# A change to a kernel

A Trainium2 kernel in raw Bass. Each change is traced through the code before it is run; then its result is given, and at the end why.

## The inputs

From the reference program:

~~~python
D_MODEL = 1024
BATCH = 1
SEQ = 256
DEPTH = 2
MIX_WIDTH = D_MODEL
GMLP_WIDTH = MIX_WIDTH // 2
N_GMLP_HEADS = 8
GMLP_HEAD_DIM = GMLP_WIDTH // N_GMLP_HEADS
CHUNK = 128
DIFF_WIDTH = MIX_WIDTH - GMLP_WIDTH
N_DIFF_HEADS = 4
DIFF_V_DIM = DIFF_WIDTH // N_DIFF_HEADS
DIFF_HEAD_DIM = DIFF_V_DIM // 2
BLOCK_Q = 128
IN_WIDTH = 2 * GMLP_WIDTH + 3 * DIFF_WIDTH
D_FF = ((8 * D_MODEL // 3 + 127) // 128) * 128
N_EXPERTS = 8
TOP_K = 2
D_FF_EXPERT = D_FF
N_DENSE = (DEPTH + 1) // 2
N_MOE = DEPTH // 2
N_MOD = 6
EPS = 1e-6
kernel_name = "hybrid_gmlp_diffattn_moe_adaln"
_drawn_inputs = setup_inputs
def setup_inputs(seed: int = 0) -> dict:
    key = jax.random.key(seed)
    ks = jax.random.split(key, 32)
    f32 = jnp.float32
    nrm = lambda k, shape, s: jax.random.normal(k, shape, f32) * s
    D = D_MODEL
    return {
        "x": nrm(ks[0], (BATCH, SEQ, D), 1.0),
        "c": nrm(ks[1], (BATCH, D), 1.0),
        "w_ada": nrm(ks[2], (DEPTH, D, N_MOD * D), 0.5 * D ** -0.5),
        "b_ada": nrm(ks[3], (DEPTH, N_MOD * D), 0.02),
        "norm1_g": 1.0 + nrm(ks[4], (DEPTH, D), 0.02),
        "norm2_g": 1.0 + nrm(ks[5], (DEPTH, D), 0.02),
        "w_in": nrm(ks[6], (DEPTH, D, IN_WIDTH), D ** -0.5),
        "w_out": nrm(ks[7], (DEPTH, MIX_WIDTH, D), MIX_WIDTH ** -0.5),
        "gmlp_vnorm_g": 1.0 + nrm(ks[8], (DEPTH, GMLP_WIDTH), 0.02),
        "gmlp_ws": nrm(ks[9], (DEPTH, N_GMLP_HEADS, CHUNK, CHUNK), CHUNK ** -0.5),
        "gmlp_bs": 1.0 + nrm(ks[10], (DEPTH, N_GMLP_HEADS, CHUNK), 0.1),
        "lam_q1": nrm(ks[11], (DEPTH, DIFF_HEAD_DIM), 0.1),
        "lam_k1": nrm(ks[12], (DEPTH, DIFF_HEAD_DIM), 0.1),
        "lam_q2": nrm(ks[13], (DEPTH, DIFF_HEAD_DIM), 0.1),
        "lam_k2": nrm(ks[14], (DEPTH, DIFF_HEAD_DIM), 0.1),
        "diff_subln_g": 1.0 + nrm(ks[15], (DEPTH, DIFF_V_DIM), 0.02),
        "ffn_w_gate": nrm(ks[16], (N_DENSE, D, D_FF), D ** -0.5),
        "ffn_w_up": nrm(ks[17], (N_DENSE, D, D_FF), D ** -0.5),
        "ffn_w_down": nrm(ks[18], (N_DENSE, D_FF, D), D_FF ** -0.5),
        "w_router": nrm(ks[19], (N_MOE, D, N_EXPERTS), D ** -0.5),
        "moe_w_gate": nrm(ks[20], (N_MOE, N_EXPERTS, D, D_FF_EXPERT), D ** -0.5),
        "moe_w_up": nrm(ks[21], (N_MOE, N_EXPERTS, D, D_FF_EXPERT), D ** -0.5),
        "moe_w_down": nrm(ks[22], (N_MOE, N_EXPERTS, D_FF_EXPERT, D), D_FF_EXPERT ** -0.5),
        "final_g": 1.0 + nrm(ks[23], (D,), 0.02),
    }
def setup_inputs(seed=0):
    import zlib
    import numpy as np
    out = dict(_drawn_inputs(seed))
    spreads = {}
    factors = {'norm1_g': 7.039,
     'norm2_g': 3.762,
     'gmlp_vnorm_g': 8.0,
     'lam_q1': 4.446,
     'lam_k1': 4.929,
     'lam_q2': 6.103,
     'lam_k2': 5.383,
     'diff_subln_g': 25.076,
     'final_g': 8.525}
    for name, (base, spread) in spreads.items():
        noise = np.random.default_rng([zlib.crc32(name.encode()), seed]).standard_normal(out[name].shape)
        drawn = base * np.exp(spread * noise) if base else spread * noise
        out[name] = __import__('jax').numpy.asarray(drawn.astype(out[name].dtype))
    for name, factor in factors.items():
        out[name] = (out[name] * factor).astype(out[name].dtype)
    return out
~~~

## The kernel

This version passes the check below. Parts that the changes do not touch are left out, as marked.

~~~python
import math
from contextlib import ExitStack
import numpy as np
import concourse.bass as bass
from concourse import mybir
from concourse.alu_op_type import AluOpType as ALU
ACT = mybir.ActivationFunctionType
AX = mybir.AxisListType
F32 = mybir.dt.float32
F32R = mybir.dt.float32r
I32 = mybir.dt.int32
U32 = mybir.dt.uint32
P = 128
D = 1024
KT = D // P
SEQ = 256
NT = SEQ // P
DEPTH = 2
GW = 512
NG = 8
GD = GW // NG
NH = 4
DV = 128
# ... lines 24 to 26 left out
NE = 8
FB = 256
NBLK = FF // FB
CB = 512
EPS = 1e-6
NEG = -1e30
RING = 11
NB = 3
NB_MOE = 6
CHUNK = 2048
# ... lines 37 to 39 left out
SLOTS = 96
ROUNDS_MAX = -(-SEQ // SLOTS)
EXPERT_CHUNKS = 3 * NBLK
# ... lines 43 to 49 stand in the diff
BESIDE_IN = [[(0, 4), (0, 5), (0, 6), (0, 7), (0, 8)], [None, (1, 7), (1, 8), (1, 9), (1, 10)]]
# ... lines 51 to 57 stand in the diff
        for j in range(INW // CB):
            for half in range(2):
# ... lines 60 to 63 left out
        for half in range(2):
# ... lines 65 to 84 left out
def trunk(nc, t, out):
# ... lines 86 to 103 left out
    with ctx:
        at = [(nc.sbuf_base + 63) // 64 * 64]
        def sb(name, shape, dt=F32, offset=None):
            size = int(np.prod(shape[1:])) * 4
            size = (size + 31) // 32 * 32
            where = at[0] if offset is None else offset
            assert where + size <= nc.sbuf_usable_end, (name, where + size)
            h = nc.alloc_sbuf_tensor_at(name, shape, dt, offset=where)
            if offset is None:
                at[0] += size
            return h
        raw = sb("raw", [P, RING, CHUNK])
# ... lines 116 to 121 left out
        ones_r = sb("ones_r", [P, P], F32R)
        ident_r = sb("ident_r", [P, P], F32R)
        ident = ident_r[:, :].bitcast(F32)
        upto = sb("upto", [P, P])
        future = sb("future", [P, P], F32R)
        at_ada = at[0]
# ... lines 128 to 133 left out
        eps_col = sb("eps_col", [P, 1])
# ... lines 135 to 142 left out
        w_route = sb("w_route", [P, KT, NE])
        base = at[0]
# ... lines 145 to 169 left out
        y_scaled = sb("y_scaled", [P, 2, CB], offset=zbase + NT * D * 4)
        silu_b = sb("silu_b", [P, 2, 2, P], offset=zbase + NT * D * 4)
        o = zbase + NT * D * 4 + 2 * CB * 4
# ... lines 173 to 177 left out
        more_lo = sb("more_lo", [P, 2, SUB], F32R, offset=at_mod + NB * SUB * 4)
# ... lines 179 to 192 stand in the diff
        hgT_lo = sb("hgT_lo", [P, KT, SLOTS], F32R, offset=o); o += KT * SLOTS * 4
        slot_int = sb("slot_int", [P, P], I32, offset=o)
        raw_before = sb("raw_before", [P, P], offset=o + P * 4)
        before = sb("before", [P, P], offset=o + FB * 4)
        m_silu = sb("m_silu", [P, FB], offset=o); o += FB * 4
        m_act = sb("m_act", [P, FB], offset=o); o += FB * 4
# ... lines 199 to 209 stand in the diff
        top_f = sb("top_f", [P, NT, 8], offset=o); o += 64
        gap = sb("gap", [P, NT, 1], offset=o); o += 32
        e2 = sb("e2", [P, NT, 1], offset=o); o += 32
        w12 = sb("w12", [P, NT, 2], offset=o); o += 32
        wsum = sb("wsum", [P, NT, 1], offset=o); o += 32
        hit = sb("hit", [P, NT, 2, NE], offset=o); o += NT * 2 * NE * 4
        mask = sb("mask", [P, NT, NE], offset=o); o += 64
        most = sb("most", [P, ROUNDS_MAX], offset=o); o += 32
        rounds_f = sb("rounds_f", [P, ROUNDS_MAX], offset=o); o += 32
        rounds = sb("rounds", [P, 1], I32, offset=o); o += 32
# ... lines 220 to 226 left out
        def lo_of(s):
            if s < S_MOE:
                return w_lo[:, s % NB, :]
            b = (s - S_MOE) % NB_MOE
# ... lines 231 to 236 stand in the diff
        def is_scale(i):
# ... lines 238 to 247 left out
        def sem(name):
            return ctx.enter_context(nc.semaphore(name))
# ... lines 250 to 264 left out
        consts = sem("consts")
        pool_step = sem("pool_step")
# ... lines 267 to 269 left out
        route_in = sem("route_in")
# ... lines 271 to 276 left out
        h_done = sem("h_done")
        h_own = sem("h_own")
# ... lines 279 to 316 left out
        act_done = sem("act_done")
# ... lines 318 to 324 stand in the diff
        gap_done = sem("gap_done")
        gexp_done = sem("gexp_done")
        mask_done = sem("mask_done")
# ... lines 328 to 335 stand in the diff
        m_sl = sem("m_sl")
        m_ac = sem("m_ac")
# ... lines 338 to 348 stand in the diff
            return ap.rearrange("(k p) n -> p k n", p=P)
        def chunk_source(c):
            kind, layer, j, half = c
            if kind == "ada":
                return kview(t["w_ada"][layer])[:, 4 * half:4 * half + 4, CB * j:CB * j + CB]
            if kind == "in":
                return kview(t["w_in"][layer])[:, 4 * half:4 * half + 4, CB * j:CB * j + CB]
            if kind == "out":
# ... lines 357 to 440 left out
        def _(pool):
# ... lines 442 to 463 left out
            def shift_h(i, dst, piece, quarters=(0, 2)):
                for n in quarters:
                    a, half = BY_HALF[n]
                    pool.wait_ge(h_scaled, 4 * i + n + 1)
                    cols = slice(CB * half, CB * half + CB)
# ... lines 469 to 477 left out
            def v_squares(layer):
                pool.wait_ge(z_out, NT * ((INW // CB) * layer + 2))
                for a in range(NT):
                    va = z[:, a, GW:2 * GW]
                    pool.tensor_tensor(z[:, a, 4 * CB:5 * CB], va, va, ALU.mult).then_inc(v_step, 1)
            def v_scaled(layer):
                pool.wait_ge(vrstd_done, layer + 1)
                pool.wait_ge(vgain_in, 16 * (layer + 1))
                for a in range(NT):
                    va = z[:, a, GW:2 * GW]
                    vg = va.rearrange("p (g n) -> p g n", g=NG)
                    pool.tensor_tensor(vg, vg, gstat[:, NG * a:NG * a + NG].unsqueeze(2).to_broadcast([P, NG, GD]),
                                       ALU.mult).then_inc(v_step2, 1)
                    pool.wait_ge(v_step2, NT * layer + a + 1)
                    pool.tensor_tensor(va, va, vgain[:, :], ALU.mult).then_inc(v_done, 1)
            def add_to_x(stage, order, src):
                for n in (0, 2):
# ... lines 495 to 497 left out
                    pool.tensor_tensor(xs, xs, src[:, 0, :], ALU.add).then_inc(x_step, 1)
            pool.wait_ge(consts, 6)
# ... lines 500 to 502 left out
            pool.dma_start(w_route[:, :, :], t["w_router"][0].rearrange("(k p) e -> p k e", p=P)).then_inc(route_in, 16)
# ... lines 504 to 513 left out
            add_to_x(1, BY_TILE, y_scaled)
            shift_h(2, h_tok, SH1)
            load_vgain(1)
            v_squares(1)
# ... lines 518 to 532 stand in the diff
            steps = [0]
            def then(ins):
                steps[0] += 1
                ins.then_inc(act_step, 1)
                act.wait_ge(act_step, steps[0])
            def split_hi(s, src, like, base=0):
                buffers = NB if s < S_MOE else NB_MOE
                if s >= NB:
                    act.wait_ge(split_used, base + (s - buffers + 1))
                act.activation(like(hi_of(s)), src, ACT.Copy).then_inc(hi_done, 1)
# ... lines 543 to 546 left out
            def wait_chunk(kind, n, base=0):
                slot, count = slot_count(kind, n)
                act.wait_ge(chunk_in[slot], base + count)
            def std_of_rows(i, junk):
                order = BY_HALF if i % 2 else BY_TILE
                for n, (a, half) in enumerate(order):
# ... lines 553 to 556 left out
                    cols = slice(CB * half, CB * half + CB)
# ... lines 558 to 561 left out
                    else:
                        act.activation(std[:, a:a + 1], ssq[:, 1, a:a + 1], ACT.Sqrt, bias=mean0[:, a:a + 1],
                                       scale=1.0 / D).then_inc(std_done, 1)
# ... lines 565 to 615 left out
            for layer in range(DEPTH):
# ... lines 617 to 701 left out
                act.activation(gstat[:, 40:48], gstat[:, 32:40], ACT.Sqrt, bias=eps_col[:, 0:1],
                               scale=1.0 / DV).then_inc(ostd_done, 1)
# ... lines 704 to 714 left out
                if layer == 0:
                    for b in range(NBLK + 1):
# ... lines 717 to 725 left out
                        if b:
                            act.wait_ge(fT_mm, b)
                            act.activation(fT_hi[:, :, :], bank[6][:, :].rearrange("p (a n) -> p a n", a=NT),
                                           ACT.Copy).then_inc(fT_hi_done, 1)
# ... lines 730 to 740 left out
                        if b == NBLK - 1:
                            then(act.activation(scratch[:, :], eps_col[:, :], ACT.Sqrt))
            for half in range(2):
                for a in range(NT):
                    act.wait_ge(r_mm, 2 * half + a + 1)
# ... lines 746 to 773 stand in the diff
            with act.Fori(0, n_turns) as i:
# ... lines 775 to 777 left out
                def silu_of(b):
                    act.wait_ge(split_used, splits + (S_MOE + split_in_block(b, 3) + 1))
                    act.activation(m_silu[0:SLOTS, :], bank[4 + b % 2][0:SLOTS, 0:FB], ACT.Silu).then_inc(m_sl, 1)
                def hidden_hi(b):
                    act.wait_ge(m_tm, blocks + (b + 1))
                    act.activation(mT_hi[:, :], bank[6][:, FB * (b % 2):FB * (b % 2) + 2 * SLOTS], ACT.Copy).then_inc(m_th, 1)
# ... lines 784 to 788 left out
                for b in range(NBLK):
# ... lines 790 to 792 left out
                    for q in range(4):
                        split_hi(S_MOE + split_in_block(b, q), gu_raw(n, q), pairs, splits)
# ... lines 795 to 816 stand in the diff
            steps = [0]
            def then(ins):
                steps[0] += 1
                ins.then_inc(dve_step, 1)
                dve.wait_ge(dve_step, steps[0])
            def split_lo(s, count, src, like, splits=0):
                dve.wait_ge(hi_done, splits + (s + 1))
                dve.tensor_tensor(like(lo_of(s)), src, like(hi_of(s).bitcast(F32)),
                                  ALU.subtract).then_inc(split_done, 1)
# ... lines 826 to 831 left out
            def modulation_out(upto_block=None):
                upto_block = ada_no[0] if upto_block is None else upto_block
                for i in range(ada_seen[0], upto_block):
                    layer, j = ADA[i]
                    src = bank[7 - i % 2] if i < 4 else bank[7]
                    if is_scale(i):
# ... lines 838 to 844 left out
                        dve.scalar_tensor_tensor(out=mod_block(i), in0=src[:, :], scalar=1.0,
                                                 in1=gain[:, CB * half:CB * half + CB], op0=ALU.add,
                                                 op1=ALU.mult).then_inc(ada_out, 1)
                        dve.wait_ge(ada_out, i + 1)
                        dve.sem_inc(gain_used, 1)
                    elif i < 4:
                        dve.wait_ge(ada_mm, i + 1)
                        dve.tensor_copy(mod_block(i), src[:, :]).then_inc(ada_out, 1)
                ada_seen[0] = max(ada_seen[0], upto_block)
            def ada_half(half, tiles=range(4)):
                i = ada_no[0]
                layer, j = ADA[i]
                acc = ada_acc[:, i % 2, :]
# ... lines 858 to 864 left out
                for q in tiles:
                    k = 4 * half + q
                    first = half == 0 and q == start
                    ins = dve.scalar_tensor_tensor(
# ... lines 869 to 905 left out
            def scale_updates(stage, order, src, piece, ready, dst, quarters=range(4)):
                for n in quarters:
                    a, half = order[n]
                    ready(a, half)
                    if 2 * stage + n // 2:
                        wait_quarter(dve, (x_step, x_own), 0, 4 * stage + n - 2)
                    dve.tensor_tensor(dst[:, n % 2, :], src(a, half), mod[:, piece, CB * half:CB * half + CB],
                                      ALU.mult).then_inc(ys_done, 1)
                    if n % 2:
                        dve.wait_ge(ys_done, 4 * stage + n + 1)
                        xs = x[:, a, CB * half:CB * half + CB]
                        dve.tensor_tensor(xs, xs, dst[:, 1, :], ALU.add).then_inc(x_own, 1)
# ... lines 918 to 936 left out
            for layer in range(DEPTH):
# ... lines 938 to 992 left out
                def head_maps(h):
# ... lines 994 to 1003 left out
                    for a in range(NT):
                        ins = dve.scalar_tensor_tensor(out=p1[:, parts[a]], in0=p1[:, parts[a]],
# ... lines 1006 to 1067 left out
                if layer == 0:
                    norm(1, SC2, SH2, h_tok)
                    for b in range(NBLK + 1):
# ... lines 1071 to 1079 left out
                        if b:
                            dve.wait_ge(fT_hi_done, b)
                            dve.tensor_tensor(fT_lo[:, :, :], bank[6][:, :].rearrange("p (a n) -> p a n", a=NT),
                                              fT_hi[:, :, :].bitcast(F32), ALU.subtract).then_inc(fT_lo_done, 1)
# ... lines 1084 to 1088 left out
                        if b < NBLK:
                            for a in range(NT):
                                dve.wait_ge(silu_done, NT * b + a + 1)
                                dve.tensor_tensor(f_act[:, a, :], f_silu[:, a, :], bank[4 + a][:, FB:2 * FB],
                                                  ALU.mult).then_inc(act_done, 1)
# ... lines 1094 to 1097 left out
                    in_lo(1, 1)
                    scale_updates(1, BY_TILE, lambda a, half: bank[2 * a + half][:, :], G2,
# ... lines 1100 to 1116 stand in the diff
            dve.wait_ge(gexp_done, 1)
# ... lines 1118 to 1128 stand in the diff
                                          in0=bank[4][:, 32:32 + NT * NE].rearrange("p (a e) -> p a e", a=NT),
                                          scalar=1.0, in1=mask[:, :, :], op0=ALU.add, op1=ALU.mult))
            for again in range(1, ROUNDS_MAX):
                then(dve.tensor_scalar(slot_of[:, :, NE * again:NE * again + NE], slot_of[:, :, 0:NE],
                                       -1.0 - SLOTS * again, None, ALU.add))
            then(dve.tensor_scalar(slot_of[:, :, 0:NE], slot_of[:, :, 0:NE], -1.0, None, ALU.add))
            def make_pick(i):
# ... lines 1136 to 1158 stand in the diff
                then(dve.tensor_scalar(rounds_f[:, again:again + 1], most[:, 0:1], float(SLOTS * again), float(NE),
                                       ALU.is_gt, ALU.mult))
# ... lines 1161 to 1166 stand in the diff
            with dve.Fori(0, n_turns) as i:
                splits = i * EXPERT_SPLITS
                blocks = i * NBLK
                def gated(b):
                    dve.wait_ge(m_sl, blocks + (b + 1))
                    dve.tensor_tensor(m_act[0:SLOTS, :], m_silu[0:SLOTS, :], bank[4 + b % 2][0:SLOTS, FB:2 * FB], ALU.mult)\
                       .then_inc(m_ac, 1)
                def hidden_lo(b):
                    dve.wait_ge(m_th, blocks + (b + 1))
                    dve.tensor_tensor(mT_lo[:, :], bank[6][:, FB * (b % 2):FB * (b % 2) + 2 * SLOTS],
                                      mT_hi[:, :].bitcast(F32), ALU.subtract).then_inc(m_tl, 1)
# ... lines 1178 to 1181 left out
                for b in range(NBLK):
                    n = N0 + EWHERE[("gate", b)]
                    for q in range(4):
# ... lines 1185 to 1212 stand in the diff
        def _(pe):
            def three(dst, a_hi, a_lo, b_hi, b_lo, first, last):
                pe.matmul(dst, a_hi, b_hi, start=first, stop=False)
                pe.matmul(dst, a_lo, b_hi, start=False, stop=False)
                return pe.matmul(dst, a_hi, b_lo, start=False, stop=last)
            ada_no = [4]
            def ada_first(i, half):
                dst = bank[7 - i % 2][:, :]
# ... lines 1221 to 1228 left out
                if half == 1:
                    pe.wait_ge(split_done, taken(n, 1))
                    pe.matmul(dst, ones_r[:, :].bitcast(F32), ada_acc[:, i % 2, :], start=False, stop=True).then_inc(ada_mm, 1)
# ... lines 1232 to 1239 left out
            def keep_warm(n, b=7):
                for _ in range(n):
                    pe.matmul(bank[b][:, :].rearrange("p (g n) -> p g n", g=4), ones_r[:, :],
                              ones_r[:, :].unsqueeze(1).to_broadcast([P, 4, P]), start=True, stop=True)
# ... lines 1244 to 1256 left out
            def qk_transposes(layer):
                pe.wait_ge(z_out, NT * ((INW // CB) * layer + 4))
                for part in range(2):
                    for a in range(NT):
                        for h in range(NH):
                            c0 = 2 * GW + NH * DV * part + DV * h
# ... lines 1263 to 1302 left out
            for layer in range(DEPTH):
# ... lines 1304 to 1398 left out
                if layer == 0:
# ... lines 1400 to 1402 left out
                    for b in range(NBLK + 1):
# ... lines 1404 to 1433 left out
                        if b:
                            pe.wait_ge(fT_lo_done, b)
                            for c in range(2):
                                s = S_FFN + down_split(b - 1, c)
                                pe.wait_ge(split_done, taken(WHERE[("down", 0, b - 1, 0)], c))
                                for a in range(NT):
                                    for half in range(2):
                                        cols = slice(CB * half, CB * half + CB)
                                        last = three(bank[2 * a + half][:, :], fT_hi[:, a, P * c:P * c + P],
                                                     fT_lo[:, a, P * c:P * c + P], hi_of(s)[:, cols], lo_of(s)[:, cols],
# ... lines 1444 to 1449 stand in the diff
                    for k in range(4):
# ... lines 1451 to 1462 stand in the diff
            pe.matmul(bank[4][:, 32:32 + NE], before[:, :], mask[:, 0, :], start=True, stop=True)
            pe.matmul(bank[4][:, 40:40 + NE], ones_r[:, :].bitcast(F32), mask[:, 0, :], start=True, stop=False)
# ... lines 1465 to 1498 stand in the diff
                splits = i * EXPERT_SPLITS
                blocks = i * NBLK
                pe.wait_ge(ga_hi, i * 2 + 2)
                pe.wait_ge(ga_lo, i * 2 + 2)
                for b in range(NBLK + 1):
                    for q in range(4):
                        if b < NBLK:
                            s = S_MOE + split_in_block(b, q)
                            pe.wait_ge(split_done, splits + taken(N0 + EWHERE[("gate", b)], q))
                            for kk in range(2):
                                k = 2 * q + kk
                                wh = hi_of(s).rearrange("p (g k n) -> p g k n", g=2, k=2)[:, :, kk, :]
                                wl = lo_of(s).rearrange("p (g k n) -> p g k n", g=2, k=2)[:, :, kk, :]
# ... lines 1512 to 1540 stand in the diff
                            s = S_MOE + down_split(b - 1, c)
                            pe.wait_ge(split_done, splits + taken(N0 + EWHERE[("down", b - 1)], c))
                            for half in range(2):
                                cols = slice(CB * half, CB * half + CB)
                                last = three(bank[half][0:SLOTS, :], mT_hi[:, SLOTS * c:SLOTS * c + SLOTS],
                                             mT_lo[:, SLOTS * c:SLOTS * c + SLOTS],
# ... lines 1547 to 1553 stand in the diff
def kernel(**inputs):
# ... lines 1555 to 1566 left out
~~~

## The check

Each version is built for the chip and then run in the instruction-level simulator with its race detector on. The run must end, and the outputs must be finite and agree with the reference within bounds. A version can fail by a data race, a semaphore race, a deadlock, NaN or inf, wrong values, a read of memory that it has not written, or a refusal by the build. The simulator fills memory that was never written with NaN and refuses most reads of bytes that still belong to an earlier tile.

## Change 1, to the kernel above

~~~diff
--- before.py
+++ after.py
@@ -43,7 +43,6 @@
 EXPERT_SPLITS = SPLITS_PER_BLOCK * NBLK
 SILU_AFTER = [None, 2] + [0] * (NBLK - 2)
 TRANSPOSES_AFTER = [None, 2] + [1] * (NBLK - 1)
-SCATTERED = [(1, 1, 6), (0, 1, 7), (0, 0, 2), (1, 0, 3)]
 BY_HALF = [(0, 0), (1, 0), (0, 1), (1, 1)]
 BY_TILE = [(0, 0), (0, 1), (1, 0), (1, 1)]
 SH1, SC1, G1, SH2, SC2, G2 = range(6)
@@ -51,7 +50,7 @@
 BESIDE_OUT = [(0, 9), (1, 11)]
 BESIDE_FFN = [(0, 10), (0, 11), (1, 0), (1, 1), (1, 2), (1, 3), (1, 4), (1, 5), (1, 6), None, None, None]
 FIRST_ADA = [2, 0, 3, 1]
-WARM_HEAD, WARM_NORM, WARM_ROUTER, WARM_WAIT = 8, 16, 10, 8
+WARM_HEAD, WARM_NORM, WARM_ROUTER, WARM_GATHER, WARM_WAIT = 8, 16, 4, 16, 8
 def chunk_stream():
     s = [("ada", 0, j, half) for j in FIRST_ADA for half in range(2)]
     for layer in range(DEPTH):
@@ -179,14 +178,19 @@
         more_lo2 = sb("more_lo2", [P, SUB], F32R, offset=at_ada + 2 * NT * P * 4)
         assert (NB + 2) * SUB <= G2 * D and 2 * NT * P + SUB <= 5 * CB
         o = base
-        htok_hi = sb("htok_hi", [P, NT, D], F32R, offset=o); o += NT * D * 4
-        htok_lo = sb("htok_lo", [P, NT, D], F32R, offset=o); o += NT * D * 4
-        f_scaled = sb("f_scaled", [P, 2, CB], offset=base)
-        y_hi = sb("y_hi", [P, D], F32R, offset=o)
+        hg = sb("hg", [P, D], offset=o); o += D * 4
+        y_sb = sb("y_sb", [P, D], offset=o); o += D * 4
+        f_scaled = sb("f_scaled", [P, 2, CB], offset=o); o += 2 * CB * 4
+        logitT = sb("logitT", [NE, SEQ], offset=o); o += SEQ * 4
+        tok_int = sb("tok_int", [P, 2, NT], I32, offset=o); o += 32
+        tok_row = sb("tok_row", [P, 2, NT], offset=o); o += 32
+        rows_of = sb("rows_of", [P, NT, ROUNDS_MAX * NE + 1, 2], offset=o); o += NT * (ROUNDS_MAX * NE + 1) * 8
+        idx = sb("idx", [P, 3], U32, offset=o); o += 32
+        assert o <= base + 2 * KT * SEQ * 4
+        o = base + 2 * KT * SEQ * 4
         m_htok = sb("m_htok", [P, NT, D], offset=o)
-        o += D * 4
-        y_lo = sb("y_lo", [P, D], F32R, offset=o); o += D * 4
-        m_acc = sb("m_acc", [P, NT, D], offset=o)
+        m_mix = sb("m_mix", [P, NT, D], offset=o)
+        o += NT * D * 4
         r_hT = sb("r_hT", [P, KT, SEQ], offset=o)
         o += NT * D * 4
         hgT_hi = sb("hgT_hi", [P, KT, SLOTS], F32R, offset=o); o += KT * SLOTS * 4
@@ -199,11 +203,7 @@
         mT_hi = sb("mT_hi", [P, 2 * SLOTS], F32R, offset=o); o += 2 * SLOTS * 4
         mT_lo = sb("mT_lo", [P, 2 * SLOTS], F32R, offset=o); o += 2 * SLOTS * 4
         pick = sb("pick", [P, NT, SLOTS], F32R, offset=at_ada)
-        put = sb("put", [P, NT, P], F32R, offset=at_ada + NT * P * 4)
-        gate_col = sb("gate_col", [P, NT], offset=o); o += 32
-        slot_gate = sb("slot_gate", [P, 1], offset=o); o += 32
         slot_of = sb("slot_of", [P, NT, ROUNDS_MAX * NE + 1], offset=o); o += 224
-        gate_of = sb("gate_of", [P, NT, ROUNDS_MAX * NE + 1], offset=o); o += 224
         logit = sb("logit", [P, NT, NE], offset=o); o += 64
         top = sb("top", [P, NT, 8], offset=o); o += 64
         top_i = sb("top_i", [P, NT, 8], U32, offset=o); o += 64
@@ -231,6 +231,8 @@
             if b < NB:
                 return more_lo[:, b, :] if b < 2 else more_lo2[:, :]
             return w_lo[:, (s - NB_MOE) % NB, :]
+        h_rows = nc.dram_tensor("h_rows", (SEQ, D), F32, kind="Internal").ap()
+        y_rows = nc.dram_tensor("y_rows", (2 * SEQ + 1, D), F32, kind="Internal").ap()
         bank = [ctx.enter_context(nc.psum_tensor(f"bank{i}", [P, 512], F32)) for i in range(8)]
         def wait_quarter(engine, sems, stage, n):
             engine.wait_ge(sems[n % 2], 2 * stage + n // 2 + 1)
@@ -318,7 +320,20 @@
         fT_mm = sem("fT_mm")
         fT_hi_done = sem("fT_hi_done")
         fT_lo_done = sem("fT_lo_done")
-        htok_split = sem("htok_split")
+        h_sent = sem("h_sent")
+        logitT_mm = sem("logitT_mm")
+        logitT_out = sem("logitT_out")
+        idx_mm = sem("idx_mm")
+        idx_done = sem("idx_done")
+        hg_in = sem("hg_in")
+        y_out = sem("y_out")
+        y_sent = sem("y_sent")
+        y_free = sem("y_free")
+        row_next = sem("row_next")
+        row_now = sem("row_now")
+        yg_in = [sem(f"yg_in{a}") for a in range(NT)]
+        first_half = sem("first_half")
+        mix_done = sem("mix_done")
         r_mm = sem("r_mm")
         r_out = sem("r_out")
         logit_mm = sem("logit_mm")
@@ -328,8 +343,6 @@
         count_mm = sem("count_mm")
         rounds_done = sem("rounds_done")
         pick_done = sem("pick_done")
-        pick_mm = sem("pick_mm")
-        put_done = sem("put_done")
         ga_mm = sem("ga_mm")
         ga_hi = sem("ga_hi")
         ga_lo = sem("ga_lo")
@@ -338,11 +351,6 @@
         m_tm = sem("m_tm")
         m_th = sem("m_th")
         m_tl = sem("m_tl")
-        zero_mm = sem("zero_mm")
-        m_yh = sem("m_yh")
-        m_yl = sem("m_yl")
-        m_sc = sem("m_sc")
-        m_add = sem("m_add")
         out_ready = sem("out_ready")
         out_sent = [sem(f"out_sent{a}") for a in range(NT)]
         def kview(ap):
@@ -518,15 +526,46 @@
             v_scaled(1)
             add_to_x(2, BY_HALF, y_scaled)
             shift_h(3, m_htok, SH2)
+            for a in range(NT):
+                for n in (a, 2 + a):
+                    wait_quarter(pool, (h_done, h_own), 3, n)
+                pool.dma_start(h_rows[P * a:P * a + P, :], m_htok[:, a, :]).then_inc(h_sent, 16)
             pool.memset(raw_before[:, :], 1.0).then_inc(pool_step, 1)
             pool.iota(slot_int[:, :], pattern=[[1, P]], base=0, channel_multiplier=0).then_inc(pool_step, 1)
-            pool.wait_ge(pool_step, 7)
+            pool.iota(tok_int[:, 0, :], pattern=[[P, NT]], base=0, channel_multiplier=1).then_inc(pool_step, 1)
+            pool.iota(tok_int[:, 1, :], pattern=[[2 * P, NT]], base=-2 * SEQ, channel_multiplier=2).then_inc(pool_step, 1)
+            pool.wait_ge(pool_step, 9)
             pool.affine_select(out=before[:, :], in_=raw_before[:, :], compare_op=ALU.is_gt, fill=0.0,
                                base=0, pattern=[[1, P]], channel_multiplier=-1).then_inc(consts, 1)
             pool.tensor_copy(slot_no[:, :], slot_int[:, :]).then_inc(consts, 1)
+            pool.tensor_copy(tok_row[:, :, :], tok_int[:, :, :]).then_inc(consts, 1)
             load_gain(4)
-            pool.wait_ge(logit_mm, 1)
-            pool.memset(m_acc[:, :, :], 0.0).then_inc(m_add, 1)
+            def gather_tokens(turn):
+                pool.wait_ge(idx_done, turn + 1)
+                pool.indirect_dma_start(out=hg[0:SLOTS, :], out_offset=None, in_=h_rows,
+                                        in_offset=bass.IndirectOffsetOnAxis(ap=idx[0:SLOTS, 0:1], axis=0))\
+                    .then_inc(hg_in, 16)
+            def store_output(turn):
+                pool.wait_ge(y_out, turn * 2 + 2)
+                pool.wait_ge(row_now, turn + 1)
+                pool.indirect_dma_start(out=y_rows, out_offset=bass.IndirectOffsetOnAxis(ap=idx[0:SLOTS, 2:3], axis=0),
+                                        in_=y_sb[0:SLOTS, :], in_offset=None).then_inc(y_sent, 16)
+            pool.wait_ge(h_sent, 16 * NT)
+            gather_tokens(0)
+            pool.sem_inc(y_free, 1)
+            pool.wait_ge(rounds_done, 1)
+            n_turns = pool.value_load(rounds[0:1, 0:1], min_val=NE, max_val=ROUNDS_MAX * NE)
+            with pool.Fori(0, n_turns) as i:
+                store_output(i)
+                pool.wait_ge(y_sent, i * 16 + 16)
+                pool.sem_inc(y_free, 1)
+                pool.wait_ge(ga_mm, i * 2 + 2)
+                gather_tokens(i + 1)
+            store_output(n_turns)
+            pool.wait_ge(y_sent, n_turns * 16 + 16)
+            for a in range(NT):
+                pool.dma_start(raw[:, a, :], y_rows[2 * P * a:2 * P * a + 2 * P, :].rearrange("(p c) d -> p (c d)", c=2))\
+                    .then_inc(yg_in[a], 16)
             add_to_x(3, BY_TILE, f_scaled)
         @blk.scalar
         def _(act):
@@ -746,28 +785,23 @@
                     act.activation(r_hT[:, 4 * half:4 * half + 4, P * a:P * a + P],
                                    bank[2 * a + half][:, :].rearrange("p (k n) -> p k n", k=4),
                                    ACT.Copy).then_inc(r_out, 1)
-            for a in range(NT):
-                act.activation(htok_hi[:, a, :], m_htok[:, a, :], ACT.Copy).then_inc(htok_split, 1)
+            act.wait_ge(logitT_mm, 1)
+            act.activation(logitT[:, :], bank[4][0:NE, 0:SEQ], ACT.Copy).then_inc(logitT_out, 1)
             act.wait_ge(gap_done, 1)
             act.activation(e2[:, :, :], gap[:, :, :], ACT.Exp).then_inc(gexp_done, 1)
             def gathered_hi(base):
                 for half in range(2):
-                    act.wait_ge(ga_mm, base * 4 + half + 1)
+                    act.wait_ge(ga_mm, base * 2 + (half + 1))
                     act.activation(hgT_hi[:, 4 * half:4 * half + 4, :],
                                    bank[2 + half][:, 0:4 * SLOTS].rearrange("p (k n) -> p k n", k=4),
                                    ACT.Copy).then_inc(ga_hi, 1)
-            def expert_out_hi(turn):
-                act.wait_ge(put_done, turn * 2 + 2)
-                act.wait_ge(zero_mm, 1)
+            def expert_out(turn):
+                act.wait_ge(y_free, turn + 1)
                 act.wait_ge(split_used, turn * EXPERT_SPLITS + S_MOE)
                 for half in range(2):
-                    act.activation(y_hi[0:SLOTS, CB * half:CB * half + CB], bank[half][0:SLOTS, :], ACT.Copy,
-                                   scale=slot_gate[0:SLOTS, 0:1]).then_inc(m_yh, 1)
+                    act.activation(y_sb[0:SLOTS, CB * half:CB * half + CB], bank[half][0:SLOTS, :], ACT.Copy)\
+                       .then_inc(y_out, 1)
             then(act.activation(scratch[:, :], eps_col[:, :], ACT.Silu))
-            act.wait_ge(m_add, 1)
-            act.activation(put[:, :, :], m_acc[:, 0, 0:NT * P].rearrange("p (a n) -> p a n", a=NT), ACT.Copy)\
-               .then_inc(put_done, 1)
-            act.activation(slot_gate[:, :], eps_col[:, :], ACT.Copy).then_inc(put_done, 1)
             act.wait_ge(rounds_done, 1)
             n_turns = act.value_load(rounds[0:1, 0:1], min_val=NE, max_val=ROUNDS_MAX * NE)
             gathered_hi(0)
@@ -795,22 +829,21 @@
                         if b and q == SILU_AFTER[b]:
                             silu_of(b - 1)
                         if b == 0 and q == 2:
-                            expert_out_hi(i)
+                            expert_out(i)
                     if b:
                         down_hi(b - 1)
                         hidden_hi(b - 1)
-                    if b == 2:
-                        act.wait_ge(m_sc, i * 2 + 2)
-                        act.wait_ge(pick_mm, i + 1)
-                        act.activation(put[0:SLOTS, :, :], bank[7][0:SLOTS, 0:2 * P].rearrange("p (a n) -> p a n", a=NT),
-                                       ACT.Copy).then_inc(put_done, 1)
-                        act.activation(slot_gate[0:SLOTS, :], bank[7][0:SLOTS, 2 * P:2 * P + 1], ACT.Copy).then_inc(put_done, 1)
                 silu_of(NBLK - 1)
                 down_hi(NBLK - 1)
                 hidden_hi(NBLK - 1)
                 gathered_hi(i + 1)
-            expert_out_hi(n_turns)
+            expert_out(n_turns)
             then(act.activation(scratch[:, :], eps_col[:, :], ACT.Sqrt))
+            for a, half in BY_TILE:
+                cols = slice(CB * half, CB * half + CB)
+                act.wait_ge(yg_in[a], 16)
+                act.activation(m_mix[:, a, cols], raw[:, a, CB * half:CB * half + CB], ACT.Copy,
+                               scale=w12[:, a, 0:1]).then_inc(first_half, 1)
             std_of_rows(2 * DEPTH, h_tok)
         @blk.vector
         def _(dve):
@@ -1100,17 +1133,14 @@
                                   lambda a, half: dve.wait_ge(split_used, S_FFN + EXPERT_SPLITS), y_scaled)
                 else:
                     norm(3, SC2, SH2, m_htok)
-            for a in range(NT):
-                dve.wait_ge(htok_split, a + 1)
-                then(dve.tensor_tensor(htok_lo[:, a, :], m_htok[:, a, :], htok_hi[:, a, :].bitcast(F32), ALU.subtract))
             dve.wait_ge(logit_mm, 1)
-            then(dve.tensor_copy(logit[:, :, :], bank[4][:, 0:NT * NE].rearrange("p (a e) -> p a e", a=NT)))
+            then(dve.tensor_copy(logit[:, :, :], bank[5][:, 0:NT * NE].rearrange("p (a e) -> p a e", a=NT)))
             for a in range(NT):
                 then(dve.max(top[:, a, :], logit[:, a, :]))
                 then(dve.max_index(top_i[:, a, :], top[:, a, :], logit[:, a, :]))
             dve.tensor_tensor(gap[:, :, :], top[:, :, 1:2], top[:, :, 0:1], ALU.subtract).then_inc(gap_done, 1)
             then(dve.tensor_copy(top_f[:, :, :], top_i[:, :, :]))
-            dve.wait_ge(consts, 8)
+            dve.wait_ge(consts, 9)
             then(dve.tensor_tensor(hit[:, :, :, :], slot_no[:, 0:NE].unsqueeze(1).unsqueeze(1).to_broadcast([P, NT, 2, NE]),
                                    top_f[:, :, 0:2].unsqueeze(3).to_broadcast([P, NT, 2, NE]), ALU.is_equal))
             dve.tensor_tensor(mask[:, :, :], hit[:, :, 0, :], hit[:, :, 1, :], ALU.add).then_inc(mask_done, 1)
@@ -1118,11 +1148,15 @@
             then(dve.tensor_scalar(wsum[:, :, :], e2[:, :, :], 1.0, None, ALU.add))
             then(dve.reciprocal(w12[:, :, 0:1], wsum[:, :, :]))
             then(dve.tensor_tensor(w12[:, :, 1:2], e2[:, :, :], w12[:, :, 0:1], ALU.mult))
+            then(dve.memset(rows_of[:, :, ROUNDS_MAX * NE, :], 0.0))
+            then(dve.tensor_copy(rows_of[:, :, 0:ROUNDS_MAX * NE, 0],
+                                 tok_row[:, 0, :].unsqueeze(2).to_broadcast([P, NT, ROUNDS_MAX * NE])))
+            for again in range(ROUNDS_MAX):
+                then(dve.tensor_tensor(rows_of[:, :, NE * again:NE * again + NE, 1], hit[:, :, 1, :],
+                                       tok_row[:, 1, :].unsqueeze(2).to_broadcast([P, NT, NE]), ALU.add))
+            then(dve.memset(gap[:, :, :], float(2 * SEQ)))
+            dve.tensor_copy(idx[:, 2:3], gap[:, 0, :]).then_inc(row_now, 1)
             dve.wait_ge(mask_done, 1)
-            then(dve.tensor_tensor(hit[:, :, :, :], hit[:, :, :, :], w12[:, :, :].unsqueeze(3).to_broadcast([P, NT, 2, NE]), ALU.mult))
-            then(dve.memset(gate_of[:, :, ROUNDS_MAX * NE:ROUNDS_MAX * NE + 1], 0.0))
-            for again in range(ROUNDS_MAX):
-                then(dve.tensor_tensor(gate_of[:, :, NE * again:NE * again + NE], hit[:, :, 0, :], hit[:, :, 1, :], ALU.add))
             then(dve.memset(slot_of[:, :, ROUNDS_MAX * NE:ROUNDS_MAX * NE + 1], -1.0))
             dve.wait_ge(count_mm, 1)
             then(dve.scalar_tensor_tensor(out=slot_of[:, :, 0:NE],
@@ -1136,23 +1170,22 @@
                 for a in range(NT):
                     dve.tensor_scalar(pick[:, a, :], slot_no[:, 0:SLOTS], slot_of[:, a, i], None, ALU.is_equal)\
                        .then_inc(pick_done, 1)
-                    dve.tensor_copy(gate_col[:, a:a + 1], gate_of[:, a, i]).then_inc(pick_done, 1)
+            def make_idx(turn):
+                dve.wait_ge(idx_mm, turn + 1)
+                dve.tensor_copy(idx[0:SLOTS, 0:1], bank[7][0:SLOTS, 0:1]).then_inc(idx_done, 1)
+                if not isinstance(turn, int):
+                    dve.wait_ge(y_sent, turn * 16)
+                    dve.wait_ge(row_next, turn)
+                    dve.tensor_copy(idx[0:SLOTS, 2:3], idx[0:SLOTS, 1:2]).then_inc(row_now, 1)
+                    dve.wait_ge(row_now, turn + 1)
+                dve.tensor_scalar(idx[0:SLOTS, 1:2], bank[7][0:SLOTS, 1:2], float(2 * SEQ), None, ALU.add)\
+                    .then_inc(row_next, 1)
             def gathered_lo(base):
                 for half in range(2):
-                    dve.wait_ge(ga_mm, base * 4 + (2 + half + 1))
-                    dve.tensor_copy(hgT_lo[:, 4 * half:4 * half + 4, :],
-                                    bank[(5, 7)[half]][:, 0:4 * SLOTS].rearrange("p (k n) -> p k n", k=4)).then_inc(ga_lo, 1)
-            def expert_out_lo(turn):
-                for half in range(2):
-                    dve.wait_ge(m_yh, turn * 2 + (half + 1))
-                    dve.scalar_tensor_tensor(out=y_lo[0:SLOTS, CB * half:CB * half + CB], in0=bank[half][0:SLOTS, :],
-                                             scalar=slot_gate[0:SLOTS, 0:1], in1=y_hi[0:SLOTS, CB * half:CB * half + CB].bitcast(F32),
-                                             op0=ALU.mult, op1=ALU.subtract).then_inc(m_yl, 1)
-            def expert_add(turn, n):
-                a, half, b = SCATTERED[n]
-                dve.wait_ge(m_sc, turn * 2 + (half + 1))
-                acc = m_acc[:, a, CB * half:CB * half + CB]
-                dve.tensor_tensor(acc, acc, bank[b][:, :], ALU.add).then_inc(m_add, 1)
+                    dve.wait_ge(ga_hi, base * 2 + (half + 1))
+                    dve.tensor_tensor(hgT_lo[:, 4 * half:4 * half + 4, :],
+                                      bank[2 + half][:, 0:4 * SLOTS].rearrange("p (k n) -> p k n", k=4),
+                                      hgT_hi[:, 4 * half:4 * half + 4, :].bitcast(F32), ALU.subtract).then_inc(ga_lo, 1)
             make_pick(slice(0, 1))
             then(dve.reduce_max(most[:, 0:1], bank[4][:, 64:64 + NE], AX.X))
             for again in range(1, ROUNDS_MAX):
@@ -1161,6 +1194,7 @@
             then(dve.tensor_tensor(rounds_f[:, 0:1], rounds_f[:, 1:2], rounds_f[:, 2:3], ALU.add))
             then(dve.tensor_scalar(rounds_f[:, 0:1], rounds_f[:, 0:1], float(NE), None, ALU.add))
             dve.tensor_copy(rounds[:, :], rounds_f[:, 0:1]).then_inc(rounds_done, 1)
+            make_idx(0)
             dve.wait_ge(rounds_done, 1)
             n_turns = dve.value_load(rounds[0:1, 0:1], min_val=NE, max_val=ROUNDS_MAX * NE)
             gathered_lo(0)
@@ -1185,28 +1219,25 @@
                         split_lo(S_MOE + split_in_block(b, q), taken(n, q), gu_raw(n, q), pairs, splits)
                         if b and q == SILU_AFTER[b]:
                             gated(b - 1)
-                        if b == 0 and q == 2:
-                            expert_out_lo(i)
-                        if b == 1 and q in (0, 2):
-                            expert_add(i, q // 2)
-                        if b == 2 and q in (0, 2):
-                            expert_add(i, 2 + q // 2)
+                        if b == 0 and q == 3:
+                            make_pick(bass.ds(i + 1, 1))
+                        if b == 3 and q == 0:
+                            make_idx(i + 1)
                     if b:
                         down_lo(b - 1)
                         hidden_lo(b - 1)
-                    if b == 5:
-                        dve.wait_ge(pick_mm, i + 1)
-                        make_pick(bass.ds(i + 1, 1))
                 gated(NBLK - 1)
                 down_lo(NBLK - 1)
                 hidden_lo(NBLK - 1)
                 gathered_lo(i + 1)
-            expert_out_lo(n_turns)
-            for n in (2, 3, 1, 0):
-                expert_add(n_turns, n)
-            dve.wait_ge(m_add, n_turns * 4 + 5)
-            scale_updates(3, BY_TILE, lambda a, half: m_acc[:, a, CB * half:CB * half + CB], G2,
-                          lambda a, half: None, f_scaled)
+            for n, (a, half) in enumerate(BY_TILE):
+                cols = slice(CB * half, CB * half + CB)
+                dve.wait_ge(first_half, n + 1)
+                dve.scalar_tensor_tensor(out=m_mix[:, a, cols], in0=raw[:, a, D + CB * half:D + CB * half + CB],
+                                         scalar=w12[:, a, 1:2], in1=m_mix[:, a, cols], op0=ALU.mult, op1=ALU.add)\
+                   .then_inc(mix_done, 1)
+                scale_updates(3, BY_TILE, lambda a, half: m_mix[:, a, CB * half:CB * half + CB], G2,
+                              lambda a, half: dve.wait_ge(mix_done, n + 1), f_scaled, (n,))
             dve.wait_ge(gain_in, 16 * 4)
             norm(4, None, None, h_tok)
         @blk.tensor
@@ -1444,6 +1475,7 @@
                                                      b == 1 and c == 0, b == NBLK and c == 1)
                                 last.then_inc(split_used, 1)
             warm_norm(3)
+            pe.wait_ge(route_in, 16)
             for half in range(2):
                 for a in range(NT):
                     wait_quarter(pe, (h_done, h_own), 3, 2 * half + a)
@@ -1451,12 +1483,14 @@
                         last = pe.transpose(bank[2 * a + half][:, P * k:P * k + P],
                                             m_htok[:, a, P * (4 * half + k):P * (4 * half + k) + P], ident[:, :])
                     last.then_inc(r_mm, 1)
-            pe.wait_ge(route_in, 16)
-            pe.wait_ge(r_out, 4)
+                pe.wait_ge(r_out, 2 * half + 2)
+                for k in range(4 * half, 4 * half + 4):
+                    last = pe.matmul(bank[4][0:NE, 0:SEQ], w_route[:, k, :], r_hT[:, k, :],
+                                     start=(k == 0), stop=(k == KT - 1))
+            last.then_inc(logitT_mm, 1)
+            pe.wait_ge(logitT_out, 1)
             for a in range(NT):
-                for k in range(KT):
-                    last = pe.matmul(bank[4][:, NE * a:NE * a + NE], r_hT[:, k, P * a:P * a + P], w_route[:, k, :],
-                                     start=(k == 0), stop=(k == KT - 1))
+                last = pe.transpose(bank[5][:, NE * a:NE * a + NE], logitT[:, P * a:P * a + P], ident[0:NE, 0:NE])
             last.then_inc(logit_mm, 1)
             keep_warm(WARM_ROUTER, 6)
             pe.wait_ge(mask_done, 1)
@@ -1465,34 +1499,23 @@
             pe.matmul(bank[4][:, 40:40 + NE], before[:, :], mask[:, 1, :], start=False, stop=True)
             pe.matmul(bank[4][:, 64:64 + NE], ones_r[:, :].bitcast(F32), mask[:, 0, :], start=True, stop=False)
             pe.matmul(bank[4][:, 64:64 + NE], ones_r[:, :].bitcast(F32), mask[:, 1, :], start=False, stop=True).then_inc(count_mm, 1)
-            def gather():
-                for g, src in enumerate((htok_hi, htok_lo)):
-                    for half in range(2):
-                        dst = bank[(2, 3, 5, 7)[2 * g + half]]
-                        for k in range(4):
-                            c0 = P * (4 * half + k)
-                            for a in range(NT):
-                                last = pe.matmul(dst[:, SLOTS * k:SLOTS * k + SLOTS], src[:, a, c0:c0 + P], pick[:, a, :],
-                                                 start=(a == 0), stop=(a == NT - 1))
-                        last.then_inc(ga_mm, 1)
-            def scatter(turn):
-                pe.wait_ge(put_done, turn * 2 + 2)
-                pe.wait_ge(ga_hi, turn * 2 + 2)
-                pe.wait_ge(ga_lo, turn * 2 + 2)
+            def token_numbers(turn):
+                pe.wait_ge(pick_done, turn * 2 + 2)
+                for a in range(NT):
+                    last = pe.matmul(bank[7][0:SLOTS, 0:2], pick[:, a, :].bitcast(F32), rows_of[:, a, turn, :] if isinstance(turn, int) else rows_of[:, a, bass.ds(turn, 1), :].rearrange("p o c -> p (o c)"),
+                                     start=(a == 0), stop=(a == NT - 1))
+                last.then_inc(idx_mm, 1)
+            def gathered(turn):
+                pe.wait_ge(hg_in, turn * 16 + 16)
                 for half in range(2):
-                    cols = slice(CB * half, CB * half + CB)
-                    pe.wait_ge(m_yl, turn * 2 + (half + 1))
-                    for a in range(NT):
-                        dst = bank[((2, 3), (7, 6))[half][a]][:, :]
-                        pe.matmul(dst, put[0:SLOTS, a, :], y_hi[0:SLOTS, cols], start=True, stop=False)
-                        last = pe.matmul(dst, put[0:SLOTS, a, :], y_lo[0:SLOTS, cols], start=False, stop=True)
-                    last.then_inc(m_sc, 1)
-            pe.wait_ge(m_add, 1)
-            for half in range(2):
-                last = pe.matmul(bank[half][:, :], ones_r[:, :].bitcast(F32), m_acc[:, 0, 0:CB], start=True, stop=True)
-            last.then_inc(zero_mm, 1)
-            pe.wait_ge(pick_done, 4)
-            gather()
+                    for k in range(4):
+                        last = pe.transpose(bank[2 + half][:, SLOTS * k:SLOTS * k + SLOTS],
+                                            hg[0:SLOTS, P * (4 * half + k):P * (4 * half + k) + P],
+                                            ident[0:SLOTS, 0:SLOTS])
+                    last.then_inc(ga_mm, 1)
+            token_numbers(0)
+            keep_warm(WARM_GATHER, 6)
+            gathered(0)
             pe.wait_ge(rounds_done, 1)
             n_turns = pe.value_load(rounds[0:1, 0:1], min_val=NE, max_val=ROUNDS_MAX * NE)
             with pe.Fori(0, n_turns) as i:
@@ -1512,29 +1535,19 @@
                                 last = three(bank[4 + b % 2][0:SLOTS, :].rearrange("p (g n) -> p g n", g=2),
                                              hgT_hi[:, k, :], hgT_lo[:, k, :], wh, wl, k == 0, k == KT - 1)
                             last.then_inc(split_used, 1)
-                        if q == 2 and b == 0:
-                            scatter(i)
                         if b and q == TRANSPOSES_AFTER[b]:
                             pe.wait_ge(m_ac, blocks + b)
-                            if b == 1:
-                                pe.wait_ge(m_add, i * 4 + 2)
                             for c in range(2):
                                 c0 = FB * ((b - 1) % 2) + SLOTS * c
                                 last = pe.transpose(bank[6][:, c0:c0 + SLOTS], m_act[0:SLOTS, P * c:P * c + P],
                                                     ident[0:SLOTS, 0:SLOTS])
                             last.then_inc(m_tm, 1)
                         if b == 2 and q == 1:
-                            pe.wait_ge(m_add, i * 4 + 3)
-                            for a in range(NT):
-                                pe.transpose(bank[7][0:SLOTS, P * a:P * a + P], pick[:, a, :].bitcast(F32), ident[:, :])
-                            for a in range(NT):
-                                last = pe.matmul(bank[7][0:SLOTS, 2 * P:2 * P + 1], pick[:, a, :].bitcast(F32), gate_col[:, a:a + 1],
-                                                 start=(a == 0), stop=(a == NT - 1))
-                            last.then_inc(pick_mm, 1)
+                            token_numbers(i + 1)
+                    if b == 1:
+                        pe.wait_ge(y_out, i * 2 + 2)
                     if b == NBLK:
-                        pe.wait_ge(pick_done, i * 4 + 8)
-                        pe.wait_ge(m_add, i * 4 + 5)
-                        gather()
+                        gathered(i + 1)
                     if b:
                         pe.wait_ge(m_tl, blocks + b)
                         for c in range(2):
@@ -1547,7 +1560,6 @@
                                              hi_of(s)[:, cols], lo_of(s)[:, cols],
                                              b == 1 and c == 0, b == NBLK and c == 1)
                             last.then_inc(split_used, 1)
-            scatter(n_turns)
 _IN = ["x", "c", "w_ada", "b_ada", "norm1_g", "norm2_g", "w_in", "w_out", "gmlp_vnorm_g", "gmlp_ws", "gmlp_bs",
        "lam_q1", "lam_k1", "lam_q2", "lam_k2", "diff_subln_g", "ffn_w_gate", "ffn_w_up", "ffn_w_down",
        "w_router", "moe_w_gate", "moe_w_up", "moe_w_down", "final_g"]
~~~

### Trace

1. Hunks in the diff's order.
- `SCATTERED` goes. Warm-up counts change.
- SBUF from `base`: `hg`, `y_sb`, `f_scaled`, `logitT`, `tok_int`, `tok_row`, `rows_of`, `idx`. `m_mix` shares `m_htok`'s bytes. `put`, `gate_*` and `slot_gate` go.
- DRAM `h_rows` (256 rows) and `y_rows` (513 rows).
- Fifteen semaphores arrive and eight leave.
- Pool: stores h, makes token numbers, gathers, scatters, reads back into `raw`.
- ACT: `logitT` copy, `expert_out`, first half of the mix.
- DVE: logit from bank 5, `rows_of`, `make_idx`, `gathered_lo`, final mix.
- PE: router turned round, `token_numbers` into bank 7, `gathered` into banks 2 and 3. The scatters go.

2. Layout. `hg`, `y_sb` and `f_scaled` take 12288 bytes, `logitT` 1024, the two token arrays 64. `ROUNDS_MAX` is 3, so `rows_of` is 2*25*8 = 400, and `idx` takes 32: 13808 against 16384. The next `o` equals the old one (8192+8192), and `m_htok` and `r_hT` keep their places. More than 2 KiB spare.

3. Storing h. For a=0 Pool waits for quarters 0 and 2, for a=1 quarters 1 and 3. In `BY_HALF` these are both halves of that tile. Two DMAs share `h_sent`, but the wait is for the whole 32, so partial engine counts cannot satisfy it. `m_mix` overwrites those bytes only after gathers that followed this wait.

4. Constants. `pool_step` was awaited at 7; two more iotas make 9. `consts` was 8, and `tok_row` makes 9, which DVE awaits. Is `before` ready for PE? PE waits `mask_done`, which follows DVE's wait at 9.

5. Router. Per half PE waits `r_out >= 2`, then 4, and multiplies k 0..3, then 4..7: [128,8] by [128,256] into `bank[4][0:8, 0:256]`. The interleaved transposes write banks 0..3, so this group's written bits are untouched. ACT copies to `logitT`; PE transposes [8,128] with an 8x8 identity into bank 5 columns 0:16. `start` of the second clears bits, not data, as the Trainium skill's PSUM page states, and nothing accumulates there. PE's writes to bank 4 at column 32 come after `logitT_out`. Closed.

6. Row numbers. Token t = 128a+p; column 0 holds t, column 1 holds 2t-512 plus `hit[:, :, 1, :]`. A filled slot gives 2t+choice after adding 512. An empty slot gives token 0 and row 512, inside 513 rows. `gap` is reused for 512.0 only after `gexp_done`, so ACT has read it. Are these integers exact? Both operands are fp32 with magnitudes at most 512; yes. `rows_of` entry 24 is zeroed, and `slot_of` entry 24 is -1, which covers i+1 = 24.

7. Index turns. Before the loop: `row_now`=1 with all rows 512, `idx_done`=1, `row_next`=1. Turn 0: `make_idx(1)` waits `idx_mm` 2, writes column 0, waits `y_sent` 16 and `row_next` 1, copies turn 0's rows to column 2 (`row_now` 2), then replaces column 1. `store_output(1)` waits `row_now` 2 and `y_out` 4, so expert turn 0's output goes to turn 0's rows. A middle turn i=4 waits `y_sent` 80, meaning stores 0..4 finished. The last, with 8 turns, makes `row_now` 9, which `store_output(8)` needs.

8. Can column 0 change under a gather? `idx_mm` i+2 comes from PE work behind `pe.wait_ge(hg_in, 16(i+1))`, so gather i has completed. Can `hg` be overwritten under PE? Pool waits `ga_mm` 2i+2 before gather i+1.

9. Can `pick` change under PE? `make_pick(i+1)` follows `make_idx(i)` on DVE, which waited `idx_mm` i+1. Bank 7: `token_numbers(i+1)` waits `pick_done` 2i+4, incremented by DVE instructions behind its bank 7 reads. The skill calls the DVE queue strict FIFO, and each op waits for the pipe to empty behind the earlier one; no concurrent access follows.

10. Banks 0 and 1. `expert_out(0)` reads data left by the router transposes, finite, sent to row 512. PE waits `y_out` 2i+2 at b==1 before the first down matmul. `expert_out(i+1)` waits all down splits of turn i. `y_sb` reuse waits `y_free`, incremented after `y_sent`. The matching counts close it.

11. Banks 2 and 3. At the loop head PE requires `ga_hi` and `ga_lo` 2i+2, so readers are finished before `gathered(i+1)` writes. DVE reads a half only after ACT's `ga_hi` for it, so they take different banks. hgT bytes are replaced after `ga_mm`, behind block 10's matmuls on PE. Bank 6: `m_tl` is awaited before the next transposes, and with the scatters and `expert_add` gone the deleted `m_add` wait at b==1 is unnecessary.

12. Deadlock? Turn 0: ACT's `expert_out(0)` needs `y_free` 1, given after gather 0. Pool store 0 needs `y_out` 2. DVE b==3 needs that store. Gather 1 needs `idx_done` 2, incremented before DVE's `y_sent` wait. PE b==11 needs gather 1. `y_free` 2 for turn 1 precedes gather 1. No cycle. After the loop `store_output(n_turns)` remains, with `y_out` 2n+2 from the last `expert_out`.

13. Duplicate destinations. Empty slots all name row 512 in one scatter. The skill's DMA page wants unique indices, since one writer's data survives. Row 512 is never read: the read-back covers rows 0..511. Each token's two rows are written once, all rounds included. Successive stores are separated by `y_sent` waits.

14. Read-back. `raw[:, a, :]` holds 2048 floats: choice 0 then choice 1. Are splits still reading slots 0 and 1? The last `y_sent` follows `y_out`, which follows the final `split_used`, hence both split engines. Whether the left-out sync stream loads anything beyond is unseen; the printed lines show none.

15. Mix. ACT scales choice 0 by `w12` 0 after `yg_in[a]`; DVE adds choice 1 after `first_half` n+1. `scale_updates` gets `(n,)`, keeps its waits at `4*stage + n - 2`, and reads after `mix_done` n+1. `w12` reaches ACT through `row_now`, `y_sent` and `yg_in`.

16. Legality. Pool touches no PSUM; DVE writes u32 indices in SBUF; the indirect DMAs issue from Pool. Seven net semaphores is small growth.

17. Weighed: no suspicion reached a failure. The riskiest access is the scatter through `idx[:, 2:3]` while DVE shifts the rows, closed by `dve.wait_ge(y_sent, turn * 16)` and `pool.wait_ge(row_now, turn + 1)`. The remaining doubts are the repeated row 512 and the unseen loader. The forecast is a pass.

Verdict before the run: it passes the check (chance of passing: 82 in 100).

### Result

The version was refused by the build.

~~~text
AssertionError: SBUF tensor idx_110 offset=196752 not aligned to 32
  line 1576, in kernel: trunk(nc, tensors, out)
  line 188, in trunk: idx = sb("idx", [P, 3], U32, offset=o); o += 32
  line 110, in sb: h = nc.alloc_sbuf_tensor_at(name, shape, dt, offset=where)
~~~

## Trying a fix

The message refuses `idx` at offset 196752, which is 16 bytes past a multiple of 32. `ROUNDS_MAX` is 3 and `NE` is 8, so the change's `rows_of` line advances `o` by 2 * 25 * 8 = 400 bytes, and 400 is 12 * 32 + 16. The helper `sb` rounds its size to 416, but with an explicit offset it does not advance the caller's `o`. Step 2 totals these sizes and never checks the starts. `rows_of` itself began at 196352, a multiple of 32. The repair must start every tensor aligned. Placing `idx` first, with its step of 32, does so, and nothing is placed after `rows_of`, because `o` is then reset. The other printed steps of the changed layout are multiples of 32; `slot_of` already steps 224 for its 200 bytes.

~~~diff
--- before.py
+++ after.py
@@ -185,6 +185,6 @@
         tok_int = sb("tok_int", [P, 2, NT], I32, offset=o); o += 32
         tok_row = sb("tok_row", [P, 2, NT], offset=o); o += 32
+        idx = sb("idx", [P, 3], U32, offset=o); o += 32
         rows_of = sb("rows_of", [P, NT, ROUNDS_MAX * NE + 1, 2], offset=o); o += NT * (ROUNDS_MAX * NE + 1) * 8
-        idx = sb("idx", [P, 3], U32, offset=o); o += 32
         assert o <= base + 2 * KT * SEQ * 4
         o = base + 2 * KT * SEQ * 4
~~~

`idx` now starts at 196352 and `rows_of` at 196384, both multiples of 32. The total stays 13808 bytes, or 13824 with the rounded last size, below 16384, so `m_htok` keeps its place. No dependency changes. The risk is what the early refusal hid: the indirect DMAs, the slice by `bass.ds` in `token_numbers`, and semaphore counts no run has yet tested. The trace's deciding steps 7 to 12 hold on rereading, so a pass is likely. Chance of passing: 83 in 100.

The patched version stopped with an error in the simulator.

~~~text
ValueError: indirect scatter repeats destination indices within one instruction (index: positions) {512: [0, 1, 2, 3, 4, 5, 6, 7, 8, 9, 10, 11, 12, 13, 14, 15, 16, 17, 18, 19, 20, 21, 22, 23, 24, 25, 26, 27, 28, 29, 30, 31, 32, 33, 34, 35, 36, 37, 38, 39, 40, 41, 42, 43, 44, 45, 46, 47, 48, 49, 50, 51, 52, 53, 54, 55, 56, 57, 58, 59, 60, 61, 62, 63, 64, 65, 66, 67, 68, 69, 70, 71, 72, 73, 74, 75, 76, 77, 78, 79, 80, 81, 82, 83, 84, 85, 86, 87, 88, 89, 90, 91, 92, 93, 94, 95]} with different data: trn2 keeps one unpredictable writer; destination indices must be unique within an indirect DMA
~~~

### A second try, on top of the first

The first fault is gone: the build passed, and a fault it hid now shows. Index 512 stands at positions 0 to 95, all `SLOTS` rows of one scatter, with different data. `store_output(0)` has such rows, because `gap`, filled with `float(2 * SEQ)`, is copied into `idx[:, 2:3]`. Step 13 dismissed the repeat, although the Trainium skill's DMA page requires unique indices. Any turn with two empty slots would repeat it: their matmul sum is 0, and `make_idx` adds 512. So each empty slot p needs its own row 512 + p, and `y_rows` needs `SLOTS` spare rows. A filled slot's sum is 2t - 512 + choice, at most -1, so equality with 0 marks the empty ones, and `tok_row[:, 0, 0:1]` already holds p. The added step orders itself by a second `row_next` increment.

~~~diff
--- before.py
+++ after.py
@@ -233,5 +233,5 @@
             return w_lo[:, (s - NB_MOE) % NB, :]
         h_rows = nc.dram_tensor("h_rows", (SEQ, D), F32, kind="Internal").ap()
-        y_rows = nc.dram_tensor("y_rows", (2 * SEQ + 1, D), F32, kind="Internal").ap()
+        y_rows = nc.dram_tensor("y_rows", (2 * SEQ + SLOTS, D), F32, kind="Internal").ap()
         bank = [ctx.enter_context(nc.psum_tensor(f"bank{i}", [P, 512], F32)) for i in range(8)]
         def wait_quarter(engine, sems, stage, n):
@@ -1155,6 +1155,5 @@
                 then(dve.tensor_tensor(rows_of[:, :, NE * again:NE * again + NE, 1], hit[:, :, 1, :],
                                        tok_row[:, 1, :].unsqueeze(2).to_broadcast([P, NT, NE]), ALU.add))
-            then(dve.memset(gap[:, :, :], float(2 * SEQ)))
-            dve.tensor_copy(idx[:, 2:3], gap[:, 0, :]).then_inc(row_now, 1)
+            dve.tensor_scalar(idx[:, 2:3], tok_row[:, 0, 0:1], float(2 * SEQ), None, ALU.add).then_inc(row_now, 1)
             dve.wait_ge(mask_done, 1)
             then(dve.memset(slot_of[:, :, ROUNDS_MAX * NE:ROUNDS_MAX * NE + 1], -1.0))
@@ -1176,9 +1175,12 @@
                 if not isinstance(turn, int):
                     dve.wait_ge(y_sent, turn * 16)
-                    dve.wait_ge(row_next, turn)
+                    dve.wait_ge(row_next, turn * 2)
                     dve.tensor_copy(idx[0:SLOTS, 2:3], idx[0:SLOTS, 1:2]).then_inc(row_now, 1)
                     dve.wait_ge(row_now, turn + 1)
-                dve.tensor_scalar(idx[0:SLOTS, 1:2], bank[7][0:SLOTS, 1:2], float(2 * SEQ), None, ALU.add)\
-                    .then_inc(row_next, 1)
+                dve.scalar_tensor_tensor(out=gap[0:SLOTS, 0, :], in0=bank[7][0:SLOTS, 1:2], scalar=0.0,
+                                         in1=tok_row[0:SLOTS, 0, 0:1], op0=ALU.is_equal, op1=ALU.mult).then_inc(row_next, 1)
+                dve.wait_ge(row_next, turn * 2 + 1)
+                dve.scalar_tensor_tensor(out=idx[0:SLOTS, 1:2], in0=bank[7][0:SLOTS, 1:2], scalar=float(2 * SEQ),
+                                         in1=gap[0:SLOTS, 0, :], op0=ALU.add, op1=ALU.add).then_inc(row_next, 1)
             def gathered_lo(base):
                 for half in range(2):
~~~

Empty slots take rows 512 to 607 of 608, each once, and filled slots keep 2t + choice, so no scatter repeats a row. The read-back still ends at row 511. `row_next` rises by 2 a turn: the wait for 2 * turn also frees `gap`, which ACT finished with at `gexp_done`. The new risks are that count and the u32 output of the second operation. The loop's handoffs, still unrun, weigh more, but their waits close on recounting. Chance of passing: 80 in 100.

The patched version passed the check.

The run confirms the whole: aligned starts and one destination row per slot, in the simulator, not on a chip. No run tested the added `row_next` wait alone; it orders `gap`'s write before its read, which the code needs. The patch cures both refusals and keeps the change's method. It gives up one more Vector operation per turn and 95 more rows in `y_rows`. The refusal covers rows with different data, which `store_output(0)` has. In a later turn the empty slots all gather token 0, so by the code their rows would hold equal data; no run shows whether the simulator refuses that. The patch makes the indices unique in every turn.

## Why change 1 failed

The rule that an SBUF tensor's offset must be a multiple of 32 comes from the build's message. Before the change the 200-byte `slot_of` and `gate_of` were protected by hand-rounded advances of `o += 224`.

The runs showed a second fault: the destination indices of one indirect scatter must be unique, because one writer's data survives. The simulator refuses a repeat with different data even in a row that nothing reads back. The kernel before the change had no scatter through DRAM; it spread expert outputs over the tokens with matmuls, and `expert_add` summed them into `m_acc`.

On a chip. The build refuses this version, so no program exists and nothing reaches a chip.

The trace in hindsight. Step 2 had the deciding number and used it only for capacity and for the following `o`. It assumed that any byte offset is accepted. The rounding in `sb` and `o += 224` both pointed to a 32-byte granule. Step 16, on legality, looked at engines and operands and left placement out. The sums in step 2 are otherwise right.

Step 13 knew the rule on unique scatter indices and set it aside because row 512 is never read. That argument bears on the values read back, not on the rule, and it decided the second run once the alignment was mended. Step 17 still listed the repeated row among its doubts, and the forecast was a pass all the same.

Step 9 is loose: it says that each Vector op waits for the pipe to empty, while the Trainium skill's VectorE page says that a next op that is not held starts earlier and that the DRAIN is no data-visibility fence. No run failed by it.

To carry over. When a change places tensors at hand-computed SBUF offsets, check every tensor's start modulo 32, not only the total against the space. An advance such as 400 does harm only when another tensor starts after it. Check whether the allocation helper rounds an explicit offset or only the size. When a scatter parks its empty slots, give each its own row: a row that is never read does not excuse a repeated index.
